# Scheduling of the second layer's first four modulation units inside the first layer's attention loop

A Trainium2 kernel in raw Bass, reviewed for correctness before it was run.

## The reference

~~~python
import math
import jax
import jax.numpy as jnp
from jax import lax
import numpy as np
D_MODEL = 1024
BATCH = 1
SEQ = 512
DEPTH = 2
GROUP_WIDTH = D_MODEL // 4
HEAD_DIM = 64
N_HEADS_A = GROUP_WIDTH // HEAD_DIM
DIFF_DH = HEAD_DIM // 2
N_HEADS_B = GROUP_WIDTH // HEAD_DIM
CONV_CH = GROUP_WIDTH
CONV_GROUPS = 4
CONV_K = 31
N_HEADS_D = GROUP_WIDTH // HEAD_DIM
DILATED_CFG = ((128, 1), (512, 4), (2048, 16))
GRID_W = 64
NA_KH_MAX = 8
NA_KW = 16
ROPE_THETA = 10000.0
Q_BLOCK = 128
N_GROUPS = 4
EXPERTS_PER_GROUP = 8
N_EXPERTS = N_GROUPS * EXPERTS_PER_GROUP
TOP_K_INNER = 2
D_EXPERT = D_MODEL // 2
MOE_BLOCK = 256
EPS = 1e-6
NEG_INF = -1e30
W_A = 3 * N_HEADS_A * HEAD_DIM
W_B = 3 * N_HEADS_B * HEAD_DIM
W_C = 2 * CONV_CH
W_D = 3 * N_HEADS_D * HEAD_DIM
P_IN = W_A + W_B + W_C + W_D
kernel_name = "hybrid_parallel_mixer_hmoe_block"
F32 = jnp.float32
def rms_norm(x, g):
    xf = x.astype(F32)
    y = xf * lax.rsqrt(jnp.mean(xf * xf, axis=-1, keepdims=True) + EPS)
    return (y * g.astype(F32)).astype(x.dtype)
def rotary(x):
    s, d = x.shape[1], x.shape[-1]
    inv = ROPE_THETA ** (-jnp.arange(0, d, 2, dtype=F32) / d)
    ang = jnp.arange(s, dtype=F32)[:, None] * inv[None, :]
    shp = (1, s) + (1,) * (x.ndim - 3) + (d // 2,)
    cos, sin = jnp.cos(ang).reshape(shp), jnp.sin(ang).reshape(shp)
    xf = x.astype(F32)
    x1, x2 = xf[..., : d // 2], xf[..., d // 2:]
    return jnp.concatenate([x1 * cos - x2 * sin, x2 * cos + x1 * sin], axis=-1).astype(x.dtype)
def diff_attention(q, k, v, lam_params, subln_g, layer_idx):
    b, s, h = q.shape[:3]
    lam_init = 0.8 - 0.6 * math.exp(-0.3 * layer_idx)
    lp = lam_params.astype(F32)
    lam = jnp.exp(jnp.sum(lp[0] * lp[1])) - jnp.exp(jnp.sum(lp[2] * lp[3])) + lam_init
    q, k = rotary(q), rotary(k)
    scale = DIFF_DH ** -0.5
    nqb = s // Q_BLOCK
    qb = jnp.moveaxis(q.reshape(b, nqb, Q_BLOCK, h, 2, DIFF_DH), 1, 0)
    def block(qi):
        sc = jnp.einsum('bqhce,bkhce->bhcqk', qi, k).astype(F32) * scale
        p = jax.nn.softmax(sc, axis=-1)
        a = p[:, :, 0] - lam * p[:, :, 1]
        return jnp.einsum('bhqk,bkhe->bqhe', a.astype(v.dtype), v)
    o = jnp.moveaxis(lax.map(block, qb), 0, 1).reshape(b, s, h, 2 * DIFF_DH)
    o = rms_norm(o, subln_g) * (1.0 - lam_init)
    return o.reshape(b, s, h * 2 * DIFF_DH)
def neighborhood_attention(q, k, v, rpb):
    b, s, h, e = q.shape
    rows = s // GRID_W
    kh = min(NA_KH_MAX, rows)
    kw = NA_KW
    qg = q.reshape(b, rows, GRID_W, h, e)
    kg = k.reshape(b, rows, GRID_W, h, e)
    vg = v.reshape(b, rows, GRID_W, h, e)
    ri = jnp.arange(rows)
    ci = jnp.arange(GRID_W)
    row_start = jnp.clip(ri - kh // 2, 0, rows - kh)
    row_idx = row_start[:, None] + jnp.arange(kh)[None, :]
    col_start = jnp.clip(ci - kw // 2, 0, GRID_W - kw)
    col_ok = (ci[None, :] >= col_start[:, None]) & (ci[None, :] < col_start[:, None] + kw)
    kr = kg[:, row_idx]
    vr = vg[:, row_idx]
    dr = row_idx - ri[:, None] + NA_KH_MAX - 1
    dc = jnp.clip(ci[None, :] - ci[:, None], -(kw - 1), kw - 1) + kw - 1
    bias = rpb.astype(F32)[:, dr[:, None, :, None], dc[None, :, None, :]]
    sc = jnp.einsum('bijhe,biawhe->bhijaw', qg, kr).astype(F32) * (e ** -0.5) + bias[None]
    sc = jnp.where(col_ok[:, None, :], sc, NEG_INF)
    p = jax.nn.softmax(sc.reshape(b, h, rows, GRID_W, kh * GRID_W), axis=-1).reshape(sc.shape)
    o = jnp.einsum('bhijaw,biawhe->bijhe', p.astype(v.dtype), vr)
    return o.reshape(b, s, h * e)
def conformer_conv(u, w_dw, b_dw, g_n, b_n):
    a, g = jnp.split(u, 2, axis=-1)
    z = a * jax.nn.sigmoid(g)
    z = lax.conv_general_dilated(
        z, w_dw[:, None, :].astype(z.dtype), window_strides=(1,),
        padding=[(CONV_K // 2, CONV_K // 2)], dimension_numbers=('NWC', 'WIO', 'NWC'),
        feature_group_count=CONV_CH) + b_dw.astype(z.dtype)
    b, s, ch = z.shape
    zf = z.astype(F32).reshape(b, s, CONV_GROUPS, ch // CONV_GROUPS)
    mu = jnp.mean(zf, axis=-1, keepdims=True)
    var = jnp.mean(jnp.square(zf - mu), axis=-1, keepdims=True)
    zn = ((zf - mu) * lax.rsqrt(var + EPS)).reshape(b, s, ch) * g_n.astype(F32) + b_n.astype(F32)
    return jax.nn.silu(zn).astype(u.dtype)
def dilated_branch(q, k, v, dilation, n_side):
    b, s, h, e = q.shape
    L = s // dilation
    blk = n_side
    nb = -(-L // blk)
    Lp = nb * blk
    def split(t):
        return t.reshape(b, L, dilation, h, e).transpose(0, 2, 1, 3, 4).reshape(b * dilation, L, h, e)
    qs, ks, vs = split(q), split(k), split(v)
    qb = jnp.pad(qs, ((0, 0), (0, Lp - L), (0, 0), (0, 0))).reshape(-1, nb, blk, h, e)
    def band(t):
        tp = jnp.pad(t, ((0, 0), (blk, Lp - L + blk), (0, 0), (0, 0))).reshape(-1, nb + 2, blk, h, e)
        return jnp.concatenate([tp[:, :-2], tp[:, 1:-1], tp[:, 2:]], axis=2)
    kb, vb = band(ks), band(vs)
    qpos = jnp.arange(nb)[:, None] * blk + jnp.arange(blk)[None, :]
    kpos = jnp.arange(nb)[:, None] * blk - blk + jnp.arange(3 * blk)[None, :]
    rel = kpos[:, None, :] - qpos[:, :, None]
    ok = (jnp.abs(rel) <= n_side) & (kpos[:, None, :] >= 0) & (kpos[:, None, :] < L)
    sc = jnp.einsum('ncqhe,nckhe->nhcqk', qb, kb).astype(F32) * (e ** -0.5)
    sc = jnp.where(ok, sc, NEG_INF)
    m = jnp.max(sc, axis=-1, keepdims=True)
    pe = jnp.exp(sc - m)
    l = jnp.sum(pe, axis=-1, keepdims=True)
    o = jnp.einsum('nhcqk,nckhe->ncqhe', (pe / l).astype(v.dtype), vb)
    lse = (m + jnp.log(l))[..., 0]
    def merge(t):
        t = t.reshape((b, dilation, Lp) + t.shape[2:])[:, :, :L]
        t = jnp.swapaxes(t, 1, 2)
        return t.reshape((b, s) + t.shape[3:])
    o = merge(o.reshape(b * dilation, Lp, h, e))
    lse = merge(jnp.transpose(lse, (0, 2, 3, 1)).reshape(b * dilation, Lp, h))
    return o, lse
def dilated_attention(q, k, v):
    b, s, h, e = q.shape
    q, k = rotary(q), rotary(k)
    outs, lses = [], []
    for window, dil in DILATED_CFG:
        o, lse = dilated_branch(q, k, v, dil, window // (2 * dil))
        outs.append(o)
        lses.append(lse)
    wts = jax.nn.softmax(jnp.stack(lses, axis=0), axis=0)
    o = jnp.einsum('gbsh,gbshe->bshe', wts, jnp.stack(outs, axis=0).astype(F32))
    return o.astype(v.dtype).reshape(b, s, h * e)
def expert_dispatch(xt, eid, gates, w_gate, w_up, w_down):
    T, d = xt.shape
    A = T * TOP_K_INNER
    flat_e = eid.reshape(-1)
    flat_tok = jnp.repeat(jnp.arange(T), TOP_K_INNER, total_repeat_length=A)
    flat_g = gates.reshape(-1)
    order = jnp.argsort(flat_e)
    se, stok, sg = flat_e[order], flat_tok[order], flat_g[order]
    counts = jnp.bincount(flat_e, length=N_EXPERTS)
    seg_start = jnp.cumsum(counts) - counts
    padded = (counts + MOE_BLOCK - 1) // MOE_BLOCK * MOE_BLOCK
    pad_end = jnp.cumsum(padded)
    pad_start = pad_end - padded
    dest = pad_start[se] + jnp.arange(A) - seg_start[se]
    nblk = A // MOE_BLOCK + N_EXPERTS
    buf_tok = jnp.zeros((nblk * MOE_BLOCK,), jnp.int32).at[dest].set(stok.astype(jnp.int32))
    blk_e = jnp.minimum(jnp.searchsorted(pad_end, jnp.arange(nblk) * MOE_BLOCK, side='right'), N_EXPERTS - 1)
    xb = xt[buf_tok].reshape(nblk, MOE_BLOCK, d)
    def run(args):
        xe, e_i = args
        hdn = jax.nn.silu(xe @ w_gate[e_i]) * (xe @ w_up[e_i])
        return hdn @ w_down[e_i]
    yb = lax.map(run, (xb, blk_e)).reshape(nblk * MOE_BLOCK, d)
    contrib = yb[dest].astype(F32) * sg[:, None]
    return jnp.zeros((T, d), F32).at[stok].add(contrib).astype(xt.dtype)
def hier_moe(h, w_rg, w_re, w_gate, w_up, w_down):
    b, s, d = h.shape
    xt = h.reshape(-1, d)
    lg = (xt @ w_rg).astype(F32)
    pg = jax.nn.softmax(lg, axis=-1)
    grp = jnp.argmax(lg, axis=-1)
    p_grp = jnp.take_along_axis(pg, grp[:, None], axis=-1)
    le = jnp.einsum('td,gde->tge', xt, w_re).astype(F32)
    le = jnp.take_along_axis(le, grp[:, None, None], axis=1)[:, 0]
    top_v, top_i = lax.top_k(le, TOP_K_INNER)
    gates = p_grp * jax.nn.softmax(top_v, axis=-1)
    eid = grp[:, None] * EXPERTS_PER_GROUP + top_i
    return expert_dispatch(xt, eid, gates, w_gate, w_up, w_down).reshape(b, s, d)
def setup_inputs(seed: int = 0) -> dict:
    key = jax.random.key(seed)
    ks = jax.random.split(key, 24)
    L, D = DEPTH, D_MODEL
    nrm = lambda k, shp, sc: jax.random.normal(k, shp, F32) * sc
    return {
        "x": nrm(ks[0], (BATCH, SEQ, D), 1.0),
        "c": nrm(ks[1], (BATCH, D), 1.0),
        "w_ada": nrm(ks[2], (L, D, 6 * D), 0.5 * D ** -0.5),
        "b_ada": nrm(ks[3], (L, 6 * D), 0.01),
        "g_norm1": 1.0 + nrm(ks[4], (L, D), 0.05),
        "g_norm2": 1.0 + nrm(ks[5], (L, D), 0.05),
        "w_in": nrm(ks[6], (L, D, P_IN), D ** -0.5),
        "diff_lambda": nrm(ks[7], (L, 4, DIFF_DH), 0.1),
        "diff_subln": 1.0 + nrm(ks[8], (L, 2 * DIFF_DH), 0.05),
        "na_rpb": nrm(ks[9], (L, N_HEADS_B, 2 * NA_KH_MAX - 1, 2 * NA_KW - 1), 0.05),
        "conv_dw": nrm(ks[10], (L, CONV_K, CONV_CH), CONV_K ** -0.5),
        "conv_b": nrm(ks[11], (L, CONV_CH), 0.01),
        "conv_norm_g": 1.0 + nrm(ks[12], (L, CONV_CH), 0.05),
        "conv_norm_b": nrm(ks[13], (L, CONV_CH), 0.01),
        "w_out": nrm(ks[14], (L, D, D), D ** -0.5),
        "w_router_group": nrm(ks[15], (L, D, N_GROUPS), D ** -0.5),
        "w_router_expert": nrm(ks[16], (L, N_GROUPS, D, EXPERTS_PER_GROUP), D ** -0.5),
        "w_exp_gate": nrm(ks[17], (L, N_EXPERTS, D, D_EXPERT), D ** -0.5),
        "w_exp_up": nrm(ks[18], (L, N_EXPERTS, D, D_EXPERT), D ** -0.5),
        "w_exp_down": nrm(ks[19], (L, N_EXPERTS, D_EXPERT, D), D_EXPERT ** -0.5),
        "g_final": 1.0 + nrm(ks[20], (D,), 0.05),
    }
def reference(x, c, w_ada, b_ada, g_norm1, g_norm2, w_in, diff_lambda, diff_subln, na_rpb,
              conv_dw, conv_b, conv_norm_g, conv_norm_b, w_out, w_router_group, w_router_expert,
              w_exp_gate, w_exp_up, w_exp_down, g_final):
    b, s, d = x.shape
    ca = jax.nn.silu(c)
    for l in range(DEPTH):
        mod = ca @ w_ada[l] + b_ada[l]
        sh1, sc1, gt1, sh2, sc2, gt2 = [m[:, None, :] for m in jnp.split(mod, 6, axis=-1)]
        h = rms_norm(x, g_norm1[l]) * (1.0 + sc1) + sh1
        proj = h @ w_in[l]
        pa, pb, pc, pd = jnp.split(proj, [W_A, W_A + W_B, W_A + W_B + W_C], axis=-1)
        qa, ka, va = jnp.split(pa, 3, axis=-1)
        ya = diff_attention(qa.reshape(b, s, N_HEADS_A, 2, DIFF_DH),
                            ka.reshape(b, s, N_HEADS_A, 2, DIFF_DH),
                            va.reshape(b, s, N_HEADS_A, HEAD_DIM),
                            diff_lambda[l], diff_subln[l], l)
        qb_, kb_, vb_ = [t.reshape(b, s, N_HEADS_B, HEAD_DIM) for t in jnp.split(pb, 3, axis=-1)]
        yb = neighborhood_attention(qb_, kb_, vb_, na_rpb[l])
        yc = conformer_conv(pc, conv_dw[l], conv_b[l], conv_norm_g[l], conv_norm_b[l])
        qd, kd, vd = [t.reshape(b, s, N_HEADS_D, HEAD_DIM) for t in jnp.split(pd, 3, axis=-1)]
        yd = dilated_attention(qd, kd, vd)
        mix = jnp.concatenate([ya, yb, yc, yd], axis=-1) @ w_out[l]
        x = x + gt1 * mix
        h2 = rms_norm(x, g_norm2[l]) * (1.0 + sc2) + sh2
        x = x + gt2 * hier_moe(h2, w_router_group[l], w_router_expert[l],
                               w_exp_gate[l], w_exp_up[l], w_exp_down[l])
    return rms_norm(x, g_final)
_drawn_inputs = setup_inputs
def setup_inputs(seed=0):
    import zlib
    import numpy as np
    out = dict(_drawn_inputs(seed))
    spreads = {}
    factors = {'b_ada': 3.309,
     'g_norm1': 3.564,
     'diff_lambda': 6.464,
     'diff_subln': 4.313,
     'na_rpb': 8.0,
     'conv_b': 8.0,
     'conv_norm_g': 5.059,
     'conv_norm_b': 24.344}
    for name, (base, spread) in spreads.items():
        noise = np.random.default_rng([zlib.crc32(name.encode()), seed]).standard_normal(out[name].shape)
        drawn = base * np.exp(spread * noise) if base else spread * noise
        out[name] = jnp.asarray(drawn.astype(out[name].dtype))
    for name, factor in factors.items():
        out[name] = (out[name] * factor).astype(out[name].dtype)
    return out
~~~

## The kernel before

This version passed the check below.

Parts that the change does not touch are left out, as marked.

~~~python
from contextlib import ExitStack
import concourse.bass as bass
from concourse import mybir
ALU = mybir.AluOpType
ACT = mybir.ActivationFunctionType
AX_X = mybir.AxisListType.X
F32 = mybir.dt.float32
I32 = mybir.dt.int32
U32 = mybir.dt.uint32
P = 128
D, S, DEPTH = 1024, 512, 2
TT = S // P
KD = D // P
NMOD = 6
GW = D // 4
HD = 64
DIFF = HD // 2
NH = GW // HD
P_IN = 3 * GW * 3 + 2 * GW
TAPS = 31
HALO = TAPS // 2
DVE_TAPS = 8
GRID_W, GRID_H, NA_W = 64, S // 64, 16
RPB_H, RPB_W = 15, 31
NG, EPG = 4, 8
NE = NG * EPG
DE = D // 2
KE = DE // P
NLOG = NG + NE
EPS = 1e-6
NEG = -1e30
HALF = P // 2
CAP = P
NBLK = S // CAP
SLOTS = 6
UNITS_ADA = NMOD * D // 512
WIN_COLS = [(6 * GW, 512), (8 * GW, 512), (10 * GW, 256), (0, 512), (2 * GW, 256), (3 * GW, 512), (5 * GW, 256)]
ADA_STEP = 4
NORM1_UNITS = 4
GROUPS = "DAB"
FIRST_F = {"A": 0, "B": 2, "C": 4, "D": 6}
NO_SLOT = 4096
SUBLN_INIT = [0.8 - 0.6 * 2.718281828459045 ** (-0.3 * i) for i in range(DEPTH)]
CONSTS = {"ident": 128, "before": 128, "groupmean": 128, "ones": 128, "iota": P, "ids": 2 * TT, "bit": NE, "first": NG,
          "cosA": TT * DIFF, "sinA": TT * DIFF, "cosD": TT * HD, "sinD": TT * HD, "colmask": GRID_W, "eps": 1}
C_AT, _n = {}, 0
for _k, _w in CONSTS.items():
    C_AT[_k] = _n
    _n += _w
NCONST = _n
TILES = [(g, hp, t, h) for g in GROUPS for hp in range(2) for t in range(TT) for h in range(2)]
NTILE = len(TILES)
NOUT = NTILE // 2
NSTEP = NTILE + 7
NPROB = 4
NA0 = NOUT // 3
SUBLN_STEP = 4 * NA0 + 4
ROOT_STEP = SUBLN_STEP + 1
def leaves(step):
    j = (step - 6) // 2
    if step >= 6 and step % 2 == 0 and not NA0 <= j < 2 * NA0 and j < NOUT:
        return [j]
    j = NA0 + (step - ROOT_STEP - 2) // 2
    return [j] if step % 2 and NA0 <= j < 2 * NA0 else []
ADA_LATER = [[(l, u) for u in range(NORM1_UNITS, UNITS_ADA)] for l in range(DEPTH)]
ADA_NEXT = [[(l + 1, u) for u in range(NORM1_UNITS) if l + 1 < DEPTH] for l in range(DEPTH)]
def ada_at(l, step):
    n = (step - 1) // ADA_STEP
    return n if step % ADA_STEP == 1 and n < len(ADA_LATER[l]) else None
def unit_order():
    order = [("ada", 0, u) for u in range(NORM1_UNITS)]
    for l in range(DEPTH):
        order += [("win", l, n) for n in range(len(WIN_COLS))]
        order += [("ada",) + item for item in ADA_LATER[l]]
        order += [("wout", l, n) for n in range(2)]
        order += [("ada",) + item for item in ADA_NEXT[l]]
        order += [("exp", l, n) for n in range(3 * NE)]
    return order
ORDER = unit_order()
UNIT = {key: n for n, key in enumerate(ORDER)}
NMAP = NTILE + NTILE // 3
def view(t, offset, dims):
    return bass.AP(t.tensor if isinstance(t, bass.AP) else t, offset, dims)
def plan_banks():
    used, at = [0] * 8, {}
    turn = {"mm": 0, "tr": 0, "o": 0, "xT": 0}
    rings = {"mm": [0, 1, 2], "tr": [3, 4], "o": [5, 6], "xT": [3, 4, 5, 6]}
    def take(key, where):
        if isinstance(where, str):
            b = rings[where][turn[where] % len(rings[where])]
            turn[where] += 1
        else:
            b = where
        assert key not in at
        at[key] = (b, used[b])
        used[b] += 1
    for u in range(NORM1_UNITS):
        take((0, "ada", u), "mm")
        take((0, "mod", u), 7)
    for l in range(DEPTH):
        for t in range(TT):
            for half in range(2):
                take((l, "xT1", t, half), "xT")
        for i in range(4):
            take((l, "conv_in", i), "mm")
        for g in GROUPS:
            for t in range(TT):
                take((l, "qk", g, t), "mm")
                take((l, "qkT", g, t), "tr")
            for t in range(TT):
                take((l, "v", g, t), "mm")
        for i in range(NSTEP):
            if i < NTILE:
                g, hp, t, h = TILES[i]
                for c in range(2 if g == "A" else 1):
                    take((l, "score", i, c), "mm")
                take((l, "probT", i), "tr")
                if h == 0:
                    take((l, "o", i // 2), "o")
            for f in range(2):
                if i == SUBLN_STEP:
                    take((l, "mean", f), "mm")
                if i == ROOT_STEP:
                    take((l, "var", f), "mm")
        for step in range(NSTEP):
            if ada_at(l, step - 1) is not None:
                m, u = ADA_LATER[l][ada_at(l, step - 1)]
                take((m, "mod", u), 7)
            for j in leaves(step):
                take((l, "oT", j), 7)
            if ada_at(l, step) is not None:
                m, u = ADA_LATER[l][ada_at(l, step)]
                take((m, "ada", u), 7)
        for t in range(TT):
            for n in range(2):
                take((l, "out", t, n), "mm")
        for t in range(TT):
            for half in range(2):
                take((l, "xT2", t, half), "xT")
        take((l, "logits"), 7)
        for n, (m, u) in enumerate(ADA_NEXT[l]):
            if n == NORM1_UNITS // 2:
                take((l, "rank"), 5)
            take((m, "ada", u), "mm")
        if not ADA_NEXT[l]:
            take((l, "rank"), 5)
        for n, (m, u) in enumerate(ADA_NEXT[l]):
            take((m, "mod", u), (3, 4, 6, 3)[n])
        take((l, "lists"), 7)
        for b in range(7):
            at[(l, "exp", b)] = (b, used[b])
            used[b] += NE
    return at
def program(nc, a):
    bank_of = plan_banks()
    ctx = ExitStack()
    with ctx:
        def sb(name, shape, dt=F32):
            return ctx.enter_context(nc.sbuf_tensor(name, shape, dt))
        def sem(name):
            return ctx.enter_context(nc.semaphore(name))
        def dram(name, shape, dt=F32):
            return nc.dram_tensor(name, shape, dt, kind="Internal").ap()
        xn2_d = [dram(f"xn2_d{l}", (S, D)) for l in range(DEPTH)]
        yexp_d = [dram(f"yexp_d{l}", (2 * S, D)) for l in range(DEPTH)]
        ps = ctx.enter_context(nc.psum_tensor("ps", [P, 8, 512], F32))
        ring = sb("ring", [P, SLOTS, KD, 512])
        x = sb("x", [P, TT, D])
        gate = sb("gate", [P, 2, D])
        hT = sb("hT", [P, KD, S])
        yT = hT
        arena = sb("arena", [P, 9216])
        xs = arena[:, 0:TT * D].rearrange("p (t d) -> p t d", t=TT)
        qkT = {g: arena[:, 2048 * i:2048 * i + 2048].rearrange("p (f s) -> p f s", f=4) for i, g in enumerate(GROUPS)}
        v = {g: arena[:, 6144 + 1024 * i:7168 + 1024 * i].rearrange("p (t c) -> p t c", t=TT) for i, g in enumerate(GROUPS)}
        xg = [arena[:, D * j:D * j + D] for j in range(2)]
        xgT = [arena[:, 2048 + D * j:2048 + D * j + D].rearrange("p (k s) -> p k s", k=KD) for j in range(2)]
        yexp = [arena[:, 4096 + D * j:4096 + D * j + D] for j in range(2)]
        sil = [arena[:, 6144 + DE * j:6144 + DE * j + DE] for j in range(2)]
        hid = [arena[:, 7168 + DE * j:7168 + DE * j + DE] for j in range(2)]
        hidT = [arena[:, 8192 + DE * j:8192 + DE * j + DE].rearrange("p (c s) -> p c s", c=KE) for j in range(2)]
        yA = v["D"].rearrange("p t c -> p (t c)").rearrange("p (j c) -> p j c", c=P)
        masks = sb("masks", [P, 2, S])
        bias_t = [qkT[g].rearrange("p f s -> p (f s)") for g in "DA"]
        probs = sb("probs", [P, NPROB, S])
        prob = [probs[:, i, :] for i in range(NPROB)]
        probsT = sb("probsT", [P, 2, TT, P])
        probT = [probsT[:, i] for i in range(2)]
        z = sb("z", [P, 2, S + 2 * HALO])
        tmp = sb("tmp", [P, 2, S])
        yrow = [(arena[:, 4 * D:5 * D], arena[:, 5 * D:6 * D]), (arena[:, 6 * D:7 * D], arena[:, 7 * D:8 * D]),
                tuple(probs[:, 2 * k:2 * k + 2, :].rearrange("p a s -> p (a s)") for k in range(2)),
                (probsT[:, :, :, :].rearrange("p a t q -> p (a t q)"), tmp[:, :, :].rearrange("p a s -> p (a s)"))]
        ytok = sb("ytok", [P, P])
        cst = sb("cst", [P, NCONST])
        C = {k: cst[:, C_AT[k]:C_AT[k] + w] for k, w in CONSTS.items()}
        ca = sb("ca", [P, KD])
        csil = sb("csil", [P, KD])
        ca_rep = sb("ca_rep", [P, KD, 32])
        modb = sb("modb", [P, DEPTH * NMOD, KD])
        gcol = sb("gcol", [P, 2, DEPTH, KD])
        modc = sb("modc", [P, 4, KD])
        lamrow = probT[0][:, 0, :]
        lam = probT[0][:, 1, 0:2 * DIFF]
        neglam = sb("neglam", [P, 4])
        subg = sb("subg", [P, HD])
        convw = sb("convw", [P, 2, TAPS])
        convp = sb("convp", [P, 3, 2])
        ssum = sb("ssum", [P, TT])
        rstd = sb("rstd", [P, TT])
        coef = sb("coef", [P, 2])
        oss = sb("oss", [P, 2 * NA0])
        mx = sb("mx", [P, NMAP])
        negm = sb("negm", [P, NMAP])
        lsum = sb("lsum", [P, NMAP])
        rinv = sb("rinv", [P, NMAP])
        wr = sb("wr", [P, KD, NLOG])
        lg = z[:, 0, HALO:HALO + TT * NLOG].rearrange("p (t e) -> p t e", t=TT)
        lem = z[:, 1, HALO:HALO + TT * NE].rearrange("p (t e) -> p t e", t=TT)
        rt = z[:, 0, 200:280]
        top8 = z[:, 0, 300:332].rearrange("p (t n) -> p t n", t=TT)
        idx8 = sb("idx8", [P, TT, 8], U32)
        hot = prob[0][:, 0:2 * TT * NE].rearrange("p (k t e) -> p k t e", k=2, t=TT)
        hots5 = prob[1][:, 0:TT * NE + NE]
        hots = hots5[:, 0:TT * NE].rearrange("p (t e) -> p t e", t=TT)
        sums = prob[3][:, 0:TT * NE + NE].rearrange("p (t e) -> p t e", t=TT + 1)
        rkc = prob[1][:, 256:256 + TT * NE + NE]
        rk = rkc[:, 0:TT * NE].rearrange("p (t e) -> p t e", t=TT)
        hotr = prob[2][:, 0:2 * TT * NE].rearrange("p (k t e) -> p k t e", k=2, t=TT)
        over = sb("over", [P, DEPTH], I32)
        wide = [sb(f"wide{l}", [1, 2], I32) for l in range(DEPTH)]
        widef = sb("widef", [1, NE + 2])
        gates = sb("gates", [P, 2, TT])
        slot_hot = hT[:, 0:2, :].rearrange("p a (n r) -> p (a n) r", r=P)
        slot_val = hT[:, 2:4, :].rearrange("p a (n r) -> p (a n) r", r=P)
        dil = masks[:, :, :].rearrange("p a s -> p (a s)")[:, 0:2 * S - P]
        qpad = {"A": [yT[:, 0, P * n:P * n + P] for n in range(4)], "D": [yT[:, 1, P * n:P * n + P] for n in range(2)],
                "B": [masks[:, 0, P * n:P * n + P] for n in range(2)]}
        lst = masks[:, 0, 0:P].bitcast(I32)
        gidx = masks[:, 0, P:2 * P].bitcast(I32)
        gcolumn = sb("gcolumn", [P, 1], I32)
        scolumn = sb("scolumn", [P, 1], I32)
        slot_in = [sem(f"slot_in{s}") for s in range(SLOTS)]
        filled = [sem(f"bank_filled{b}") for b in range(8)]
        drained = [sem(f"bank_drained{b}") for b in range(8)]
        consts_in, x_in = sem("consts_in"), sem("x_in")
        params_in = sem("params_in")
        table_in = sem("table_in")
        silu_ready, ca_ready = sem("silu_ready"), sem("ca_ready")
        dve_chain, pool_chain = sem("dve_chain"), sem("pool_chain")
        ada_in = sem("ada_in")
        mod_ready = sem("mod_ready")
        sq_summed = sem("sq_summed")
        sq_ready = sem("sq_ready")
        oss_ready, oss_root = sem("oss_ready"), sem("oss_root")
        xs_ready = sem("xs_ready")
        halo_ready = sem("halo_ready")
        sig_ready = sem("sig_ready")
        rot_ready = sem("rot_ready")
        max_ready = sem("max_ready")
        exp_ready = sem("exp_ready")
        mix_ready = sem("mix_ready")
        pv_done = sem("pv_done")
        yA_ready = sem("yA_ready")
        bias_in, bias_ready = sem("bias_in"), sem("bias_ready")
        conv_part = sem("conv_part")
# ... lines 267 to 281 left out
        over_ready = sem("over_ready")
        over_w = [sem(f"over_weights{l}") for l in range(DEPTH)]
        over_xg = [sem(f"over_tokens{l}") for l in range(DEPTH)]
        over_pe = [sem(f"over_pe{l}") for l in range(DEPTH)]
        over_act = [sem(f"over_act{l}") for l in range(DEPTH)]
        over_dve = [sem(f"over_dve{l}") for l in range(DEPTH)]
        over_out = [sem(f"over_rows{l}") for l in range(DEPTH)]
        half_ready, comb_ready = sem("half_ready"), sem("comb_ready")
        x_done = sem("x_done")
# ... lines 291 to 293 left out
        N_PARAMS, N_TABLES = 6, 9
# ... lines 295 to 333 left out
        NQK = len(GROUPS) * TT
# ... lines 335 to 344 left out
        HE = NE // 2
        def route(dve, link, mod_out, l):
# ... lines 347 to 351 left out
            W = 2 * (S + 2 * HALO)
# ... lines 353 to 427 left out
            dve.tensor_scalar(over[:, l:l + 1], rt[:, 40:41], CAP + 0.5, None, ALU.is_ge).then_inc(over_ready, 1)
            for m, u in ADA_NEXT[l][:2]:
                mod_out(m, u)
            key = (l, "lists")
# ... lines 432 to 437 left out
            dve.tensor_tensor(gidx, lst, gidx, ALU.add).then_inc(gidx_ready, 1)
            for m, u in ADA_NEXT[l][2:]:
                mod_out(m, u)
        def experts_dve(dve, l):
# ... lines 442 to 501 left out
        def _(sp):
# ... lines 503 to 518 left out
            sp.dma_start(cst[:, :], a["consts"]).then_inc(consts_in, 16)
            for u in range(NORM1_UNITS):
                load_ada(0, u)
                if u == 1:
                    sp.dma_start(x[:, :, :], a["x"].rearrange("b (t p) d -> p (b t) d", p=P)).then_inc(x_in, 16)
            for l in range(DEPTH):
                for n, (c0, w) in enumerate(WIN_COLS):
                    unit = UNIT["win", l, n]
                    if l and n == 2:
                        sp.wait_ge(yrow_in[TT - 1], 32 * l)
                    load(unit, slot(unit)[:, :, 0:w], a["w_in"][l].rearrange("(p k) n -> p k n", k=KD)[:, :, c0:c0 + w])
                for m, u in ADA_LATER[l]:
                    load_ada(m, u)
                for n in range(2):
                    unit = UNIT["wout", l, n]
                    load(unit, slot(unit), a["w_out"][l].rearrange("(k p) n -> p k n", p=P)[:, :, 512 * n:512 * n + 512])
                for m, u in ADA_NEXT[l]:
                    load_ada(m, u)
                w3 = [a[name][l].rearrange("(i j) (p k) n -> i j p (k n)", j=2, p=P)
# ... lines 538 to 563 left out
        def _(pool):
# ... lines 565 to 571 left out
            pool.memset(z[:, :, HALO + S:], 0.0).then_inc(halo_ready, 1)
            for l in range(DEPTH):
                if l:
                    pool.wait_ge(x_done, TT * l)
                else:
                    await_unit(pool, NORM1_UNITS - 1)
                for n in range(2):
                    row = (3 * n + 2) * D
# ... lines 580 to 621 left out
                for t in range(TT):
                    for n in range(2):
                        await_drained(pool, (l, "out", t, n))
                        xh = x[:, t, 512 * n:512 * n + 512]
                        pool.tensor_tensor(xh, xh, tmp[:, n, :], ALU.add).then_inc(mixed, 1)
                if l == DEPTH - 1:
                    pool.dma_start(gate[:, 0, :], view(a["g_final"], 0, [[0, P], [1, D]])).then_inc(gfin_in, 16)
                pool.wait_ge(xn_out, 16 * TT * (l + 1))
# ... lines 630 to 676 left out
        def _(pe):
# ... lines 678 to 715 left out
            pe.wait_ge(ca_ready, 1)
            for u in range(NORM1_UNITS + 1):
                if u < NORM1_UNITS:
                    ada(0, u)
                if u:
                    mod(0, u - 1, (u - 1) % 2)
            for l in range(DEPTH):
                transposed_x(l, 1)
                await_drained(pe, (l, "xT1", TT - 1, 0))
# ... lines 725 to 812 left out
                for i in range(NSTEP):
# ... lines 814 to 819 left out
                    if ada_at(l, i - 1) is not None:
                        n = ada_at(l, i - 1)
                        mod(*ADA_LATER[l][n], n % 2)
                    for j in leaves(i):
                        leave(j)
                    if ada_at(l, i) is not None:
                        ada(*ADA_LATER[l][ada_at(l, i)])
                    if SUBLN_STEP <= i < SUBLN_STEP + 2:
                        for f in range(2):
# ... lines 829 to 842 left out
                for t in range(TT + 2):
# ... lines 844 to 853 left out
                    if 2 <= t < TT + 2:
                        logits(t - 2)
                half = NORM1_UNITS // 2
                for m, u in ADA_NEXT[l][:half]:
                    ada(m, u)
                key = (l, "rank")
# ... lines 860 to 863 left out
                fills(pe.matmul(bank(key)[:, 0:n], C["before"], hots5, start=False, stop=True), key)
                for n, (m, u) in enumerate(ADA_NEXT[l][:half]):
                    mod(m, u, n)
                for m, u in ADA_NEXT[l][half:]:
                    ada(m, u)
                key = (l, "lists")
                pe.wait_ge(slots_ready, l + 1)
                await_free(pe, key)
                fills(product(bank(key)[:, 0:P], lambda n: slot_hot[:, n, :], lambda n: slot_val[:, n, :], n=2 * TT), key)
                for n, (m, u) in enumerate(ADA_NEXT[l][half:]):
                    mod(m, u, n)
                def bank_e(b):
# ... lines 876 to 970 left out
        def _(act):
# ... lines 972 to 987 left out
            def modulate(l, which, tiles=range(TT)):
                act.wait_ge(mod_ready, UNITS_ADA * l + (NORM1_UNITS if which == 1 else UNITS_ADA))
                for t in tiles:
                    key = (l, f"xT{which}", t, 0)
# ... lines 992 to 999 left out
            def combine(l):
# ... lines 1001 to 1012 left out
                for t in (TT - 2, TT - 1):
                    act.wait_ge(x_done, TT * l + t + 1)
                    root_mean_square(t, TT * (2 * l + 2) + t)
            for l in range(DEPTH):
                if l == 0:
                    squares(l, 1)
                if l == 0:
                    for u in range(NORM1_UNITS):
                        ada_out(0, u, u % 2)
                modulate(l, 1)
# ... lines 1023 to 1086 left out
                for i in range(NSTEP):
# ... lines 1088 to 1096 left out
                    if n is not None:
                        m, u = ADA_LATER[l][n]
                        if n >= 2:
                            await_filled(act, (ADA_LATER[l][n - 2][0], "mod", ADA_LATER[l][n - 2][1]))
                        ada_out(m, u, n % 2)
                    if i == ROOT_STEP:
# ... lines 1103 to 1117 left out
                for t in range(TT + 1):
# ... lines 1119 to 1122 left out
                    if t < TT:
                        squares(l, 2, [t])
                for n, (m, u) in enumerate(ADA_NEXT[l][:2]):
                    ada_out(m, u, n)
                for n in range(2):
                    act.wait_ge(rin_ready, 2 * l + n + 1)
                    r = rt[:, 0:16] if n == 0 else rt[:, 16:20]
                    act.activation(r, r, ACT.Exp).then_inc(rexp_ready, 1)
                for n, (m, u) in enumerate(ADA_NEXT[l][2:]):
                    await_filled(act, (m, "mod", u - 2))
                    ada_out(m, u, n)
# ... lines 1134 to 1203 left out
        def _(dve):
# ... lines 1205 to 1213 left out
            def normalise(l, which, tiles=range(TT)):
                for t in tiles:
                    dve.wait_ge(sq_ready, TT * (2 * l + which - 1) + t + 1)
                    r = rstd[:, t:t + 1]
                    link(dve.reciprocal(r, ssum[:, t:t + 1]))
                    if l == DEPTH:
                        if t == 0:
                            dve.wait_ge(gfin_in, 16)
# ... lines 1222 to 1250 left out
            dve.wait_ge(ada_in, 48)
            for l in range(DEPTH):
                if l == 0:
                    normalise(l, 1)
                    for u in range(NORM1_UNITS):
                        mod_out(0, u)
                dve.wait_ge(mod_ready, UNITS_ADA * l + NORM1_UNITS)
                modulate(l, 1)
                dve.wait_ge(params_in, 16 * N_PARAMS * (l + 1))
# ... lines 1260 to 1372 left out
                def centre(f):
                    key = (l, "mean", f)
                    zc = z[:, f, HALO:HALO + S]
                    if f == 0:
                        m, u = ADA_LATER[l][-1]
                        await_filled(dve, (m, "mod", u))
                    await_filled(dve, key)
# ... lines 1380 to 1388 left out
                for i in range(NTILE + 4):
# ... lines 1390 to 1400 left out
                    if ada_at(l, i - 1) is not None:
                        mod_out(*ADA_LATER[l][ada_at(l, i - 1)])
                    if i == SUBLN_STEP:
                        subln(0)
# ... lines 1405 to 1438 left out
_INS = ["x", "c", "na_rpb", "w_ada", "b_ada", "g_norm1", "g_norm2", "w_in", "diff_lambda", "diff_subln", "conv_dw", "conv_b",
        "conv_norm_g", "conv_norm_b", "w_out", "w_router_group", "w_router_expert", "w_exp_gate", "w_exp_up",
        "w_exp_down", "g_final"]
def shape_constants():
# ... lines 1443 to 1448 left out
    out["iota"] = np.tile(np.arange(P), (P, 1))
    out["ids"] = np.arange(2 * TT)[None] * P + np.arange(P)[:, None] + 1
    out["bit"] = np.tile(2.0 ** (np.arange(NE) // 2), (P, 1))
    out["first"] = np.tile(np.arange(NG, 0, -1), (P, 1))
# ... lines 1453 to 1461 left out
    out["colmask"] = np.tile(np.where(ok, 0.0, NEG), (2, 1))
# ... lines 1463 to 1469 left out
def kernel(**inputs):
# ... lines 1471 to 1477 left out
    dc = np.clip(col[None] - col[:, None], -(RPB_W // 2), RPB_W // 2) + RPB_W // 2
    arrays["rpb"] = np.ascontiguousarray(np.moveaxis(arrays.pop("na_rpb")[..., dc], 2, 3)).reshape(DEPTH, NH, GRID_W, RPB_H * GRID_W)
    arrays["consts"], arrays["dilation"] = shape_constants()
    aps = {n: nc.dram_tensor(f"in_{n}", v.shape, mybir.dt.from_np(v.dtype), kind="ExternalInput").ap()
           for n, v in arrays.items()}
    aps["out"] = nc.dram_tensor("out_0", (1, S, D), F32, kind="ExternalOutput").ap()
# ... lines 1484 to 1487 left out
~~~

## The change

The four w_ada units that layer 1 needs for its first norm used to run in a separate group around layer 0's router. The change appends them to `ADA_LATER[0]`, so they go through the attention steps at the same one-unit-per-four-steps pace as layer 0's own units, and `ADA_NEXT` becomes empty. Weight order, bank plan and engine loops are all derived from these two lists. The router section is left with no modulation work between its rank and list products.

~~~diff
--- before.py
+++ after.py
@@ -61,10 +61,10 @@
     if step >= 6 and step % 2 == 0 and not NA0 <= j < 2 * NA0 and j < NOUT:
         return [j]
     j = NA0 + (step - ROOT_STEP - 2) // 2
     return [j] if step % 2 and NA0 <= j < 2 * NA0 else []
-ADA_LATER = [[(l, u) for u in range(NORM1_UNITS, UNITS_ADA)] for l in range(DEPTH)]
-ADA_NEXT = [[(l + 1, u) for u in range(NORM1_UNITS) if l + 1 < DEPTH] for l in range(DEPTH)]
+ADA_LATER = [[(l, u) for u in range(NORM1_UNITS, UNITS_ADA)] + [(l + 1, u) for u in range(NORM1_UNITS) if l + 1 < DEPTH] for l in range(DEPTH)]
+ADA_NEXT = [[] for l in range(DEPTH)]
 def ada_at(l, step):
     n = (step - 1) // ADA_STEP
     return n if step % ADA_STEP == 1 and n < len(ADA_LATER[l]) else None
 def unit_order():
~~~

## The check

The check is the build for the chip, then a run in the instruction-level simulator with its race detector on. The run must end, and the outputs must be finite and agree with the reference within bounds. The ways it can end:

A. it passes
B. a data race: two accesses to the same memory (SBUF, PSUM or DRAM) that nothing orders, a PSUM bank conflict among them
C. a semaphore race: a wait that different increments can meet, or an increment or clear that is not ordered with a wait and can change what the wait sees
D. deadlock or hang: instructions wait on each other for ever, whether the build finds the cycle, the simulator stops, or the run times out
E. NaN or inf turns up in an output or on the way
F. wrong values: finite, but they differ from the reference by more than the check allows
G. a read of memory that was never written or still holds another tile's data, or an access out of bounds
H. the build refuses the kernel: no space, an operand or instruction that the hardware rules do not allow, or a check of the builder such as low-precision accumulation
I. the chip stops the program with an error

## The review, before the run

**New schedule.** `UNITS_ADA` is 12 and `NORM1_UNITS` is 4. `ADA_LATER[0]` therefore grows from 8 to 12 entries, while `ADA_LATER[1]` stays at 8. `ada_at` fires at steps 1, 5, 9 and so on. The eight old units end with the ada product at step 29 and its mod product at step 30. The four new ones run ada at 33, 37, 41 and 45 and mod at 34, 38, 42 and 46. `NTILE` is 48 and `NSTEP` is 55, so all of them fit. DVE runs `range(NTILE + 4)`, which is 52 iterations, and also reaches `mod_out` at 46.

**Least trusted place: `centre(f)` on DVE.** For f == 0 it takes `m, u = ADA_LATER[l][-1]` and runs `await_filled(dve, (m, "mod", u))` before it waits for the mean. For layer 0 that key used to be (0, "mod", 11), filled at PE step 30, safely before `SUBLN_STEP`. `NA0` is 24 // 3 = 8, so `SUBLN_STEP` is 36 and `ROOT_STEP` is 37. The key is now (1, "mod", 3), which PE issues at step 46.

PE issues the two mean products at step 36 and the two var products at step 37. In `plan_banks` the ring "mm" has three banks. At steps 36 and 37 the takes run mean 0, mean 1, score of tile 37 (group B, one score), var 0. Var 0 therefore takes the bank of mean 0, and PE must wait for mean 0 to be drained. `centre(0)` is the reader of mean 0, and it now sits at the earlier wait. Var also presumably needs the centred values, though that code is not shown.

The cycle is: PE at step 37 waits for DVE's `centre(0)`, `centre(0)` waits for PE's mod product at step 46, and PE runs in program order.

In counts for bank 7, at one fill per planned key:
- The preamble gives 4 fills.
- By the var products of step 37, ten ada products, nine mod products and eight `oT` leaves have been added. That is 31.
- The awaited key is fill 44: 4 + 12 ada + 12 mod + 16 leaves (steps 6–20 and 38–45).

Nothing but PE can raise the count, so DVE stays there.

`centre` cannot be placed late enough on DVE to escape this. Var 0 took the bank of mean 0 in the passing version too, so `centre(0)` must come before DVE needs anything from PE beyond step 37.

**Shared row buffer.** The `centre` wait probably protects a buffer that `ada_out` also writes. Removing it would not be a safe cure, because units at steps 37 to 45 would still use that buffer. As written, DVE halts before it could overwrite it, so a race is unlikely to come first.

**Checked and sound.**
- Bank 7 order: the plan and PE both go mod, leaves, ada within a step. No key is taken twice, since `ADA_NEXT` is empty and the layer 1 units 0–3 appear only in layer 0's steps.
- `rank` goes to bank 5 by `if not ADA_NEXT[l]`, the path layer 1 already used.
- `mod_ready`: layer 0's second norm waits for 12 and layer 1's first norm for 16. Layer 0's units come first in the list, so the counts keep their meaning.
- `modb` has separate storage for both layers (`DEPTH * NMOD`).
- `unit_order` follows the list: 12 ada units, then wout, then the experts. PE consumes them in the same order and SP loads them through the same list.
- ACT's two-row alternation still waits for mod n−2 before it rewrites a row.
- `ADA_NEXT[l][:2]`, `[2:]` and `[:half]` become empty loops without an index error.
- Layer 1's last unit is still (1, 11) at step 30, so that layer would be unaffected.
- Shapes, dtypes and arithmetic do not change.

Chances: A 4%, B 3%, C 1%, D 89%, E 0.5%, F 1.5%, G 0.5%, H 0.4%, I 0.1%.

Forecast: D.

## The result

The version deadlocked.

~~~text
DeadlockException: Deadlock detected!
simulate(): machine quiescent with 16 timeline(s) still parked — deadlock:
  core 0 I-104: parked on SemWait { wait: SyncWait { sync_type: semaphore, id: 113, ant_name: Some("bank_filled7"), wait_mode: sem_ge_imm, wait_value: Some(37), wait_reg: None }, receive_overhead_ns: 0 }
  core 0 I-3439: parked on SemWait { wait: SyncWait { sync_type: semaphore, id: 150, ant_name: Some("stat_ready"), wait_mode: sem_ge_imm, wait_value: Some(1), wait_reg: None }, receive_overhead_ns: 12 }
  core 0 I-484: parked on SemWait { wait: SyncWait { sync_type: semaphore, id: 115, ant_name: Some("bank_drained1"), wait_mode: sem_ge_imm, wait_value: Some(34), wait_reg: None }, receive_overhead_ns: 35 }
  core 0 I-486: parked on DeviceAcquire { device: Engine { engine: Pool, component: WAIT_STAGE }, role: OTHER, parts: DeviceParts { mask: 65535, mode: 0 } }
  core 0 I-488: parked on DeviceAcquire { device: Engine { engine: Pool, component: WAIT_STAGE }, role: OTHER, parts: DeviceParts { mask: 65535, mode: 0 } }
  core 0 I-490: parked on DeviceAcquire { device: Engine { engine: Pool, component: WAIT_STAGE }, role: OTHER, parts: DeviceParts { mask: 65535, mode: 0 } }
  core 0 I-492: parked on DeviceAcquire { device: Engine { engine: Pool, component: WAIT_STAGE }, role: OTHER, parts: DeviceParts { mask: 65535, mode: 0 } }
  core 0 I-494: parked on DeviceAcquire { device: Engine { engine: Pool, component: WAIT_STAGE }, role: OTHER, parts: DeviceParts { mask: 65535, mode: 0 } }
  core 0 I-496: parked on DeviceAcquire { device: Engine { engine: Pool, component: WAIT_STAGE }, role: OTHER, parts: DeviceParts { mask: 65535, mode: 0 } }
  core 0 I-498: parked on DeviceAcquire { device: Engine { engine: Pool, component: WAIT_STAGE }, role: OTHER, parts: DeviceParts { mask: 65535, mode: 0 } }
  core 0 I-500: parked on DeviceAcquire { device: Engine { engine: Pool, component: WAIT_STAGE }, role: OTHER, parts: DeviceParts { mask: 65535, mode: 0 } }
  core 0 I-7033: parked on DeviceAcquire { device: Engine { engine: Activation, component: WAIT_STAGE }, role: OTHER, parts: DeviceParts { mask: 65535, mode: 0 } }
  core 0 I-7033: parked on SemWait { wait: SyncWait { sync_type: semaphore, id: 140, ant_name: Some("max_ready"), wait_mode: sem_ge_imm, wait_value: Some(54), wait_reg: None }, receive_overhead_ns: 8 }
  core 0 I-7035: parked on DeviceAcquire { device: Engine { engine: Activation, component: WAIT_STAGE }, role: OTHER, parts: DeviceParts { mask: 65535, mode: 0 } }
[cut]
~~~

## The repair

A later version passed the same check. Against the failing version:

~~~diff
--- before.py
+++ after.py
@@ -29,19 +29,19 @@
 NLOG = NG + NE
 EPS = 1e-6
 NEG = -1e30
 HALF = P // 2
 CAP = P
 NBLK = S // CAP
 SLOTS = 6
 UNITS_ADA = NMOD * D // 512
 WIN_COLS = [(6 * GW, 512), (8 * GW, 512), (10 * GW, 256), (0, 512), (2 * GW, 256), (3 * GW, 512), (5 * GW, 256)]
-ADA_STEP = 4
+ADA_STEP = 3
 NORM1_UNITS = 4
 GROUPS = "DAB"
 FIRST_F = {"A": 0, "B": 2, "C": 4, "D": 6}
 NO_SLOT = 4096
 SUBLN_INIT = [0.8 - 0.6 * 2.718281828459045 ** (-0.3 * i) for i in range(DEPTH)]
 CONSTS = {"ident": 128, "before": 128, "groupmean": 128, "ones": 128, "iota": P, "ids": 2 * TT, "bit": NE, "first": NG,
           "cosA": TT * DIFF, "sinA": TT * DIFF, "cosD": TT * HD, "sinD": TT * HD, "colmask": GRID_W, "eps": 1}
 C_AT, _n = {}, 0
 for _k, _w in CONSTS.items():
~~~

## Why

**The fault.** The longer `ADA_LATER[0]` moved the target of a wait that names its key through the end of the list:

`m, u = ADA_LATER[l][-1]`
`await_filled(dve, (m, "mod", u))`

For l = 0 this key was (0, "mod", 11). Entry n's mod product runs at step 4n + 2, so PE issued it at step 30. With twelve entries the key is (1, "mod", 3), issued at step 46. `SUBLN_STEP` is 36 and `ROOT_STEP` is 37, so the target crossed from before the mean and var products to after them.

**Code order.** On PE, the var products at step 37 come first and the mod product at step 46 comes later. On DVE, the wait for that mod product stands at the top of `centre(0)`, before the wait for the mean. PE at step 37 waits for DVE, and DVE in `centre(0)` waits for PE's step 46.

**The tool's lines.**
- I-3439, `stat_ready` at 1, fits PE at the var products. Its number lies between those of the Pool and Activation entries, as the pe block does. The lines that raise `stat_ready` are left out; `centre(0)` is the likely source.
- I-104, `bank_filled7` at 37, fits SP. Before step 38 bank 7 has 31 fills. Step 38 adds a mod and a leaf, steps 39 and 40 a leaf each, and step 41 a leaf and then the ada product of (1, 2), which is fill 37. That unit is number 21 in `ORDER`; with `SLOTS = 6` its slot goes to unit 27. SP waits for a free slot and is a bystander.
- I-484, `bank_drained1` at 34, is Pool. The "mm" ring makes 100 takes before (0, "out", 0, 0), so that key is the 34th of bank 1. Pool stands at its first `await_drained(pool, (l, "out", t, n))`.
- I-7033, `max_ready` at 54, is Activation. If that semaphore counts one per score map, 16 + 32 maps precede group B, and 54 is tile 37.

All four fit a stop around step 37. SP's position adds that fill 31, the ada product of step 37, had landed. In PE's loop it stands just before the mean and var block.

**The repair.** `ADA_STEP = 3` is its only change. Entry n's mod product now runs at step 3n + 2, so entry 11 runs at step 35. The awaited key becomes fill 4 + 12 + 12 + 8 = 36 of bank 7, and PE issues it before the mean products of step 36. The wait in `centre` is kept and can be met. This removes the cycle rather than hiding it, and the passing run confirms it. That is one step before the mean products and two before the var products, where PE needs `centre(0)`. Layer 1's eight units move earlier too, ending at step 23, but they were never part of the fault.

**Not settled.** The printed list is cut, and DVE's own wait, fill 44 of bank 7, is not in it. The body of `load`, the rest of `centre` and its call site are left out. So is what the wait protects; replacing it by a wait for (0, "mod", 11) is not run.

## On a chip

It would hang on a chip too: both waits are ordinary semaphore waits, and, with `centre(0)` taken as the source of `stat_ready`, each is met only by an instruction queued behind the other engine's blocked one. The Trainium skill, "Debugging Trainium Hangs", lists an unsatisfiable set of semaphore waits as a cause of kernel hangs; no chip run is shown.

## The review in hindsight

The forecast was right, and the deciding step was to follow `ADA_LATER[l][-1]` to its user in `centre` and put a step number on it: "The key is now (1, "mod", 3), which PE issues at step 46." Set against steps 36 and 37, that closes the cycle. The counts 31 and 44 for bank 7 hold, and the 37 in the tool's first line falls between them.

One detail carries less weight than the review gave it. It held PE mainly by the bank: "PE must wait for mean 0 to be drained." The run shows a wait on `stat_ready`, which the review had only as "Var also presumably needs the centred values". Both point to `centre(0)`, though the line behind `stat_ready` is left out; the conclusion is unaffected.

The review spoke of the var bank and the shared row buffer, but did not note that a denser pace would put the last unit back before step 36. With `ADA_STEP` at 3, the same formula gives 35.

## What to carry to other kernels

When a schedule list grows, search for every use of its last element or its length: a wait on `[-1]` moves with the list even though its line is unchanged. Compute the step at which the awaited work is issued and compare it with the first step at which its producer needs the waiter. Here eight units at a pace of four ended at step 30, twelve at step 46, and twelve at a pace of three at step 35, against the var products of step 37, where PE first needs `centre(0)` as far as the printed code shows.
